# A change to a kernel

A Trainium2 kernel in raw Bass. Each change is traced through the code before it is run; then its result is given, and at the end why.

## The inputs

From the reference program:

~~~python
D_MODEL = 1024
BATCH = 1
SEQ = 256
DEPTH = 2
N_META = 16
N_MIXERS = 2
N_A_LAYERS = (DEPTH + 1) // 2
N_B_LAYERS = DEPTH // 2
DA_HEADS = 8
DA_HEAD_DIM = D_MODEL // (2 * DA_HEADS)
DA_V_DIM = 2 * DA_HEAD_DIM
Q_BLOCK = 128
SUBLN_EPS = 1e-5
RW_HEAD_DIM = 64
RW_HEADS = D_MODEL // RW_HEAD_DIM
RW_DECAY_LORA = 64
RW_AAA_LORA = 64
RW_GATE_LORA = 160
RW_N_MIX = 6
RW_LNX_EPS = 64e-5
D_FF = 2816
N_EXPERTS = 8
TOP_K = 2
D_FF_EXPERT = 3584
LN_EPS = 1e-5
DEEPNORM_ALPHA = (2.0 * DEPTH) ** 0.25
DEEPNORM_BETA = (8.0 * DEPTH) ** -0.25
N_EVEN = (DEPTH + 1) // 2
N_ODD = DEPTH // 2
MLA_HEADS = 8
MLA_Q_RANK = 384
MLA_KV_RANK = 256
MLA_NOPE = 64
MLA_ROPE = 32
MLA_V = 64
MLA_QK = MLA_NOPE + MLA_ROPE
RET_HEADS = 8
RET_DK = 64
RET_DV = 64
RET_CHUNK = 128
RET_DECAY_BASE = 5.0
GLA_HEADS = 4
GLA_DK = 128
GLA_DV = 256
GLA_GATE_RANK = 16
GLA_TAU = 16.0
GLA_CHUNK = 64
CONV_W = 3
ROPE_THETA = 10000.0
EPS = 1e-6
EVEN_OUT = MLA_HEADS * MLA_V + RET_HEADS * RET_DV
def setup_inputs(seed=0):
    out = dict(first_inputs(seed))
    for name, value in second_inputs(seed + 1).items():
        if name != "x":
            out[name + "_2"] = value
    return out
def setup_inputs(seed=0):
    import zlib
    import numpy as np
    out = dict(_drawn_inputs(seed))
    spreads = {}
    factors = {'attn_lam_k2': 5.596,
     'attn_subln_g': 2.674,
     'rw_k_k': 3.286,
     'rw_lnx_g': 3.473,
     'rw_lnx_b': 3.015,
     'mla_q_norm_2': 8.0,
     'mla_kv_norm_2': 8.0,
     'mla_q_head_norm_2': 8.0,
     'mla_k_head_norm_2': 8.0,
     'ret_out_norm_2': 18.808,
     'mix_norm_odd_2': 2.926,
     'gla_b_gate_fwd_2': 3.871,
     'gla_b_gate_bwd_2': 3.927,
     'gla_out_norm_2': 19.209,
     'ffn_conv_b_2': 13.97,
     'ffn_norm_2': 8.0}
    for name, (base, spread) in spreads.items():
        noise = np.random.default_rng([zlib.crc32(name.encode()), seed]).standard_normal(out[name].shape)
        drawn = base * np.exp(spread * noise) if base else spread * noise
        out[name] = __import__('jax').numpy.asarray(drawn.astype(out[name].dtype))
    for name, factor in factors.items():
        out[name] = (out[name] * factor).astype(out[name].dtype)
    return out
~~~

## The kernel

This version passes the check below. Parts that the changes do not touch are left out, as marked.

~~~python
import numpy as np
import concourse.bass as bass
from concourse import mybir
from contextlib import ExitStack, nullcontext
D, T0, T1, C = 1024, 272, 256, 56
FF, FE, NE = 2816, 3584, 8
ALPHA = float(4.0 ** 0.25)
LAM_INIT = 0.8 - 0.6 * float(np.exp(0.0))
BW = 3072
RING = 3
SLOTS = 2
PIECE = 1024
# ... lines 13 to 38 left out
    t += tiles_of("rw_o", g("rw_w_o", 0), 8, cuts(D, 128))
# ... lines 40 to 79 left out
def pack_stream(inp):
# ... lines 81 to 84 left out
    for b, w in blocks:
        dst = out[off:off + 128 * w].reshape(128, w)
        for (name, get, nk, c0, cw, pw), x in b:
            src = get(inp)[:, c0:c0 + cw]
# ... lines 89 to 134 left out
    at, out = 0, {}
# ... lines 136 to 140 left out
    at, n = columns(items)
# ... lines 142 to 206 left out
        self.sem, self.n, self.at = sem, 0, {}
    def on(self, *key):
        self.n += 1
        if key:
            assert self.at.setdefault(key, self.n) == self.n, key
        return self.sem, 1
    def mark(self, *key):
        assert self.at.setdefault(key, self.n) == self.n, key
    def now(self):
        return self.sem, self.n
# ... lines 217 to 222 left out
    def wait_ge(self, *events):
        for sem, v in events:
            if v > self.past.get(id(sem), 0):
                self.eng.wait_ge(sem, v)
                self.past[id(sem)] = v
# ... lines 228 to 243 left out
        self.at, self.gone = {}, {}
# ... lines 245 to 247 left out
    def take(self, key, n=1):
        b = self.turn
        if b % n or b + n > 8:
            b = -(-b // n) * n % 8
        self.turn = (b + n) % 8
        free = [ev for k in self.held[b:b + n] if k is not None for ev in self.gone.get(k, ())]
        self.held[b:b + n] = [key] * n
        self.at[key] = b
        return b, free
# ... lines 257 to 259 left out
def split_plan(blocks):
    flat = [(t, bi, x) for bi, (b, _) in enumerate(blocks) for t, x in b]
    high, low, slot, before = {}, {}, {}, {}
    at = {"next": 0, "piece": 0, "low": None, "ahead": True}
# ... lines 264 to 308 left out
def build(nc, x_d, ws_d, par_d, con_d, dis_d, scn_d, rel_d, ow_d, moe_d, pos_d, out_d):
    fp32, i32, u32, f32r = mybir.dt.float32, mybir.dt.int32, mybir.dt.uint32, mybir.dt.float32r
    ALU, ACT, AX = mybir.AluOpType, mybir.ActivationFunctionType, mybir.AxisListType
    MUL, ADD, SUB, MAXO = ALU.mult, ALU.add, ALU.subtract, ALU.max
    ctx = ExitStack()
    with ctx:
# ... lines 315 to 325 left out
        XW = AB + 112
        NL = 2 * SLOTS * BW + 4 * XW
        NA = (208 * 1024 - 512 - 4 * (RING * BW + np_ + nc_ + 16 + AB + NL)) // 4 // 16 * 16
        with ExitStack() as c:
            sh = [sb(f"sh{i}", [128, BW], f32r, c) for i in range(SLOTS)]
            sl = [sb(f"sl{i}", [128, BW], f32r, c) for i in range(SLOTS)]
            xh = [sb(f"xh{i}", [128, XW], f32r, c) for i in range(2)]
            xl = [sb(f"xl{i}", [128, XW], f32r, c) for i in range(2)]
# ... lines 334 to 342 left out
                    choice_t = sb("choice", [128, 4 * 256], f32r, c)
# ... lines 344 to 346 left out
        PS = ps_t[:, :, :]
# ... lines 348 to 360 left out
        def at(off, *shape):
            return cut(arena, off, *shape)
        def bc(v, *shape):
            return v.broadcast_to([v.shape[0], *shape])
        def f32(v):
            return v.bitcast(fp32)
        pe, dv, ac, po = (Signal(sem(f"s_{n}_done")) for n in ("pe", "dve", "act", "pool"))
# ... lines 368 to 372 left out
        s_out, s_fd, s_fp = sem("s_out"), sem("s_moe_low_dve"), sem("s_moe_low_pool")
        few_of = [Signal(sem(f"s_few_{n}")) for n in ("pe", "dve", "act", "pool")]
        many_of = [Signal(sem(f"s_many_{n}")) for n in ("pe", "dve", "act", "pool")]
        psum = Banks()
# ... lines 377 to 401 left out
                    e.tensor_tensor(sl[s][:, c], ring[:, bi % RING, c], f32(sh[s][:, c]), SUB).then_inc(*dv.on("low", bi, p))
# ... lines 403 to 407 left out
                    e.tensor_tensor(sl[s][:, c], ring[:, bi % RING, c], f32(sh[s][:, c]), SUB).then_inc(*po.on("low", bi, p))
# ... lines 409 to 431 left out
            e.tensor_tensor(x.l[:, k:k + n, :], src, f32(x.h[:, k:k + n, :]), SUB).then_inc(*dv.on("low", x.name, k))
# ... lines 433 to 436 left out
        def tr(e, out, in_):
            k = in_.shape[0]
            return e.transpose(out, in_, con("ident")[0:k, 0:k])
# ... lines 440 to 483 left out
        def layer_norm_dve(w, e, key, src, dst, small, T, g, x):
            b = psum[key, "mean"]
            for k in range(8):
                w.wait_ge(pe[key, "mean"], dv.now())
                e.tensor_tensor(src[:, k, :], src[:, k, :], PS[:, b, 0:T], SUB).then_inc(*dv.on(key, "centred", k))
# ... lines 489 to 496 left out
            for k in range(8):
                w.wait_ge(dv.now())
                e.scalar_tensor_tensor(out=src[:, k, :], in0=src[:, k, :], scalar=par(g)[:, k:k + 1], in1=small, op0=MUL, op1=MUL).then_inc(
# ... lines 500 to 502 left out
        def layer_norm_act(w, e, key, src, dst, tmp, small, bb, x, *free):
            for k in range(8):
                w.wait_ge(dv[key, "centred", k])
                e.activation(tmp[:, k, :], src[:, k, :], ACT.Square).then_inc(*ac.on(key, "square", k))
            w.wait_ge(dv[key, "eps"])
            e.activation(small, small, ACT.Sqrt).then_inc(*ac.on(key, "root"))
            for k in range(8):
                w.wait_ge(dv[key, "scaled", k])
                e.activation(dst[:, k, :], src[:, k, :], ACT.Identity, bias=par(bb)[:, k:k + 1]).then_inc(*ac.on(key, "out", k))
# ... lines 512 to 521 left out
        def rms_norm_act(w, e, key, src, dst, tmp, small, n, x, begin, free):
            for k in range(n):
                w.wait_ge(*begin)
                e.activation(tmp[:, k, :], src[:, k, :], ACT.Square).then_inc(*ac.on(key, "square", k))
# ... lines 526 to 532 left out
        def rms_norm_dve(w, e, key, src, dst, small, n, T, g, x, begin):
# ... lines 534 to 539 left out
            for k in range(n):
                w.wait_ge(dv.now())
                e.scalar_tensor_tensor(out=dst[:, k, :], in0=src[:, k, :], scalar=par(g)[:, k:k + 1], in1=small, op0=MUL, op1=MUL).then_inc(
# ... lines 543 to 551 left out
        X = cut(xt, 0, 8, T0)
# ... lines 553 to 614 left out
        def attention_dve(w, e):
# ... lines 616 to 643 left out
            e.tensor_tensor(lam[:, 4:5], lam[:, 3:4], lam[:, 2:3], SUB).then_inc(*dv.on())
# ... lines 645 to 766 left out
        def hidden(key, T):
# ... lines 768 to 774 left out
        def hidden_pool(w, e, H, f, src, ready):
            w.wait_ge(ready, ac["hidden", H.name, f])
            e.tensor_tensor(H.l[:, f, :], src, f32(H.h[:, f, :]), SUB).then_inc(*po.on("hidden", H.name, f))
# ... lines 778 to 787 left out
        def ffn_act(w, e):
            w.wait_ge(*bar("attention"))
            for n, i in enumerate(tiles["ffn_gu"]):
                f, s = n // 2, f_sg[n // 2 % 2]
                split_high(w, e, i)
                if n % 2 == 0:
                    w.wait_ge(pe["ffn_gu", n], *([po["hidden", "ffn", f - 2]] if f > 1 else []))
                    e.activation(s[:, 0, :], PS[:, psum["ffn_gu", n], 0:T0], ACT.Sigmoid).then_inc(*ac.on("ffn sigmoid", f))
                else:
                    w.wait_ge(dv["ffn product", f])
                    e.activation(H_ffn.h[:, f, :], s[:, 1, :], ACT.Copy).then_inc(*ac.on("hidden", "ffn", f))
# ... lines 799 to 802 left out
        def ffn_dve(w, e):
            for n, i in enumerate(tiles["ffn_gu"]):
                f, s, b = n // 2, f_sg[n // 2 % 2], psum["ffn_gu", n]
                split_low(w, e, i)
                if n % 2 == 0:
                    w.wait_ge(ac["ffn sigmoid", f], *([po["hidden", "ffn", f - 2]] if f > 1 else []))
                    e.tensor_tensor(s[:, 1, :], PS[:, b, 0:T0], s[:, 0, :], MUL).then_inc(*dv.on())
                else:
                    w.wait_ge(pe["ffn_gu", n], dv.now())
                    e.tensor_tensor(s[:, 1, :], s[:, 1, :], PS[:, b, 0:T0], MUL).then_inc(*dv.on("ffn product", f))
# ... lines 813 to 851 left out
        def project_dve(w, e):
            w.wait_ge(*bar("ffn"))
            e.tensor_scalar(DP[:, :, 0:1], X[:, :, 0:1], -1.0, None, MUL).then_inc(*dv.on())
            e.tensor_tensor(DP[:, :, 1:T0], X[:, :, 0:T0 - 1], X[:, :, 1:T0], SUB).then_inc(*dv.on())
# ... lines 856 to 894 left out
        def project_act(w, e):
            w.wait_ge(*bar("ffn"))
            def part(m, k):
                if 0 <= k:
                    w.wait_ge(dv["mixed", m, k], pe["after", mix_free[m]])
# ... lines 900 to 940 left out
        def project_pool(w, e):
            w.wait_ge(*bar("ffn"))
            e.tensor_scalar(DN[:, :, T0 - 1:T0], X[:, :, T0 - 1:T0], -1.0, None, MUL).then_inc(*po.on())
            e.tensor_tensor(DN[:, :, 0:T0 - 1], X[:, :, 1:T0], X[:, :, 0:T0 - 1], SUB).then_inc(*po.on("next difference"))
# ... lines 945 to 947 left out
            w.wait_ge(pe["after", "lg"])
# ... lines 949 to 1000 left out
        def scan_pe(w, e):
            w.wait_ge(*bar("project"), IN_SCN)
            def steps(n):
                d = dirs[n]
                for hf in range(2):
                    for name, src in (("w2", HW), ("a2", HA)):
                        for i in range(4):
# ... lines 1008 to 1010 left out
                            e.matmul(PS[:, b, 0:T0], sn(name)[64 * n:64 * n + 64, c:c + 128], src[64 * n:64 * n + 64, :], start=True, stop=True).then_inc(
# ... lines 1012 to 1015 left out
                for ci, c in enumerate(d.order):
# ... lines 1017 to 1081 left out
                    by, free = psum.take(("y", *u))
# ... lines 1083 to 1085 left out
                    if ci:
                        for i, p in HEADS:
                            e.matmul(PS[own(p), by, C * i:C * i + cn], d.S[own(p), i, :], d.AR[own(p), 1, i, cs], start=False, stop=False)
# ... lines 1089 to 1100 left out
                    for i, p in HEADS:
                        last = e.matmul(PS[own(p), by, C * i:C * i + cn], d.N[own(p, cn), i, :], d.G[own(p, cn), 0, i, C:C + cn], start=False, stop=i == 7)
# ... lines 1103 to 1170 left out
        def scan_dve(w, e):
            w.wait_ge(*bar("project"), IN_SCN, IN_PAR)
            e.tensor_scalar(ka_rest, par("k_a"), -1.0, 1.0, MUL, ADD).then_inc(*dv.on("k_a rest"))
            def steps(n):
                d = dirs[n]
                for hf in range(2):
# ... lines 1177 to 1188 left out
                    e.tensor_tensor(t1, A, t1, SUB).then_inc(*dv.on("shifted", n, hf))
# ... lines 1190 to 1290 left out
        def out_pe(w, e):
# ... lines 1292 to 1307 left out
            linear_pe(w, e, "rw_o", x_ro, T0)
            layer_norm_pe(w, e, "ln10", Rr, Kr, T0, dv["rw_o"])
            pe.mark("out")
        def out_act(w, e):
# ... lines 1312 to 1328 left out
            for i in tiles["rw_o"]:
# ... lines 1330 to 1332 left out
        def out_dve(w, e):
            w.wait_ge(*bar("scan"))
            split_low(w, e, "rwkv out")
            for j, k in staged(8, 5):
                y, va = Yb[:, k, :], VA[:, k, :]
                if j == 1:
                    w.wait_ge(pe["y mean", k])
                    e.tensor_tensor(y, y, PS[:, psum["y mean", k], 0:T0], SUB).then_inc(*dv.on("y centred", k))
# ... lines 1341 to 1366 left out
            for n, i in enumerate(tiles["rw_o"]):
                split_low(w, e, i)
                w.wait_ge(pe["rw_o", n])
                e.scalar_tensor_tensor(out=Rr[:, n, :], in0=X[:, n, :], scalar=ALPHA, in1=PS[:, psum["rw_o", n], 0:T0], op0=MUL, op1=ADD).then_inc(*dv.on())
                psum.gone["rw_o", n] = [dv.now()]
            dv.mark("rw_o")
            layer_norm_dve(w, e, "ln10", Rr, X, at(2 * AB, T0), T0, "ln_g10", None)
            dv.mark("out")
        def out_pool(w, e):
# ... lines 1376 to 1385 left out
            for i in tiles["rw_o"]:
                split_low_pool(w, e, i)
            po.mark("out")
        T = T1
        XA = 8 * T
        Xm = X[:, :, 16:T0]
        SP2 = [(0, 128), (128, 128)]
        NF = FE // 128
        NU = NE * NF
        moe_ar = arena_of["moe"]
        mc, nm = columns(moe_consts())
        moe_o = 0
        def take(*shape):
            nonlocal moe_o
            v = cut(moe_ar, moe_o, *shape)
            moe_o += int(np.prod(shape))
            return v
        m_con = take(nm)
        iota, before, ones = (m_con[:, mc[n][0]:mc[n][0] + 128] for n in ("iota", "lt", "ones"))
# ... lines 1405 to 1411 stand in the diff
        OE = [v[:, :] for v in kept_parts]
        gate_of = [take(1) for _ in range(2)]
        sg_few = [take(3, 128) for _ in range(2)]
        moe_o = moe_rest
        NH = 3
# ... lines 1417 to 1422 stand in the diff
        i_router = tiles["router"][0]
        blk0 = flat[tiles["moe"][0]][1]
        def raw(u):
            return ring[:, (blk0 + u) % RING, :]
        def gate_up(u):
            return [v[u % 3][:, 0:2048].rearrange("p (k c) -> p k c", k=8) for v in (sh, sl)]
        def down_of(u):
            return [v[u % 3][:, 2048:3072] for v in (sh, sl)]
        def down_few(u):
            return [v[u % 4][:, 2048:3072] for v in (sh, sl)] if u % 4 < 3 else [v[:, :] for v in down3]
        def by_token(v, j):
            return v[j][:, 1024:2048]
        def scatter_banks(x, j):
            return 0 if x == NE - 1 and j else 6
# ... lines 1437 to 1439 left out
        def gathered(e):
            return [v[e % 2][:, 0:1024].rearrange("p (k t) -> p k t", k=8) for v in (xh, xl)]
        def routed(e):
            return [v[e % 2][:, 0:1024].rearrange("p (a b) -> p a b", a=2) for v in (xh, xl)]
        def router_pe(w, e):
# ... lines 1445 to 1447 left out
            for j in range(2):
                b, free = psum.take(("logits", j))
                w.wait_ge(*free, loaded(bi))
                for k in range(8):
                    last = e.matmul(PS[:, b, 0:8], Xm[:, k, 128 * j:128 * j + 128], wv[:, k, :], start=k == 0, stop=k == 7)
                last.then_inc(*pe.on("logits", j))
            b, free = psum.take(("places",))
            w.wait_ge(*free, IN_MOE, dv["gates"])
            e.matmul(PS[:, b, 0:8], before, s8[:, 0, :], start=True, stop=True)
            e.matmul(PS[:, b, 8:16], ones, s8[:, 0, :], start=True, stop=False)
# ... lines 1458 to 1464 stand in the diff
                w.wait_ge(pe["logits", j])
                e.tensor_tensor(lg[:, j, :], PS[:, psum["logits", j], 0:8], par("b_router"), ADD).then_inc(*dv.on())
                psum.gone["logits", j] = [dv.now()]
            w.wait_ge(dv.now())
            e.tensor_reduce(s1[:, 0:2], lg, AX.X, MAXO).then_inc(*dv.on())
            w.wait_ge(dv.now())
            e.tensor_tensor(lg, lg, bc(s1[:, 0:2, None], 2, 8), SUB).then_inc(*dv.on("logits less max"))
            w.wait_ge(ac["router exp"])
            e.tensor_reduce(s1[:, 0:2], lg, AX.X, ADD).then_inc(*dv.on())
            w.wait_ge(dv.now())
            e.reciprocal(s1[:, 2:4], s1[:, 0:2]).then_inc(*dv.on())
            w.wait_ge(dv.now())
            e.tensor_tensor(lg, lg, bc(s1[:, 2:4, None], 2, 8), MUL).then_inc(*dv.on())
            w.wait_ge(dv.now())
            for j in range(2):
# ... lines 1480 to 1482 left out
                e.tensor_tensor(g2[:, j], pj, pe_, ALU.is_equal).then_inc(*dv.on())
                w.wait_ge(dv.now(), IN_CON)
                e.tensor_tensor(g2[:, j], g2[:, j], con("before").rearrange("p (e j) -> p e j", e=8), MUL).then_inc(*dv.on())
# ... lines 1486 to 1488 left out
            e.tensor_reduce(s8, gq, AX.X, ADD).then_inc(*dv.on())
            w.wait_ge(dv.now())
            e.tensor_scalar(s8, s8, 2.0, None, ALU.is_lt).then_inc(*dv.on())
            w.wait_ge(dv.now())
            e.tensor_tensor(gt, s8, lg, MUL).then_inc(*dv.on())
            w.wait_ge(dv.now())
            e.tensor_reduce(s1[:, 0:2], gt, AX.X, ADD).then_inc(*dv.on())
            w.wait_ge(dv.now())
            e.reciprocal(s1[:, 2:4], s1[:, 0:2]).then_inc(*dv.on())
            w.wait_ge(dv.now())
            e.tensor_tensor(gt, gt, bc(s1[:, 2:4, None], 2, 8), MUL).then_inc(*dv.on("gates"))
            w.wait_ge(pe["places"])
# ... lines 1501 to 1509 stand in the diff
            e.activation(lg, lg, ACT.Exp).then_inc(*ac.on("router exp"))
# ... lines 1511 to 1516 stand in the diff
            e.dma_start(m_con, moe_d).then_inc(s_in["moe"], 16)
# ... lines 1518 to 1557 stand in the diff
                wh, wl = down_few(u)
                w.wait_ge(vf["hidden", u], (s_fp, u + 1), *([vf["kept", x - 1]] if x and f == 0 else []))
                for n in range(2):
                    q = slice(512 * n, 512 * n + 512)
                    last = mm3(e, PS[:, 4 + n, :], H_moe.h[:, u % 3, 0:128], H_moe.l[:, u % 3, 0:128], wh[:, q], wl[:, q], f == 0, f == NF - 1)
                last.then_inc(*pf.on("down", u))
            def scatter(x, j):
                b = scatter_banks(x, j)
                w.wait_ge(vf["kept", x], af["choice turned", x])
                if b == 6:
                    w.wait_ge(vf["scattered", x, 0] if j else vf["x low", x + 1] if x + 1 < NE else vf["scattered", x - 1, 1])
                for n in range(2):
                    q = slice(512 * n, 512 * n + 512)
# ... lines 1571 to 1578 stand in the diff
                    up(u, 0)
                if 0 < u <= NU:
# ... lines 1581 to 1601 stand in the diff
                e.activation(gate_of[x % 2], PS[:, 3, 256:257], ACT.Copy).then_inc(*af.on("choice turned", x))
            def gather(x):
                w.wait_ge(pf["gathered", x], *([pf["up", NF * (x - 1) - 1, 1]] if x > 1 else []))
                e.activation(routed(x)[0], PS[:, 6:8, :], ACT.Copy).then_inc(*af.on("x high", x))
            def high(u, i):
                if u < NU:
                    a, z = SLICES[i]
                    if i < 2:
                        out, free = sh[u % 3][:, a:z], [pf["up", u - 3, 1]] if u > 2 else []
                    else:
                        out, free = down_few(u)[0], [pf["down", u - 4]] if u > 3 else []
                    w.wait_ge(loaded_moe(u, i), *free)
                    e.activation(out, raw(u)[:, a:z], ACT.Copy).then_inc(*af.on("high", u, i))
# ... lines 1615 to 1627 stand in the diff
                        *af.on("hidden", u - 1))
                high(u + 1, 1)
                if u < NU:
# ... lines 1631 to 1647 stand in the diff
                w.wait_ge(af["x high", x])
                e.tensor_tensor(l, PS[:, 6:8, :], f32(h), SUB).then_inc(*vf.on("x low", x))
# ... lines 1650 to 1657 stand in the diff
                e.scalar_tensor_tensor(out=v[1], in0=PS[:, 4:6, :], scalar=gate_of[x % 2], in1=f32(v[0]), op0=MUL, op1=SUB).then_inc(*vf.on("kept", x))
            def scatter(x, j):
                b = scatter_banks(x, j)
                y = YA[:, j, :].rearrange("p (n c) -> p n c", n=2)
                w.wait_ge(pf["scattered", x, j])
                if x == 0:
# ... lines 1664 to 1675 stand in the diff
                if x and f == 2:
                    kept(x - 1)
                if u:
                    w.wait_ge(af["hidden", u - 1])
                    e.tensor_tensor(H_moe.l[:, (u - 1) % 3, 0:128], PS[:, 2, 128 * ((u - 1) % 2):128 * ((u - 1) % 2) + 128],
                                    f32(H_moe.h[:, (u - 1) % 3, 0:128]), SUB).then_inc(*vf.on("hidden", u - 1))
                low(u + 1, 1)
                if u < NU:
                    s, b = sg_few[u % 2], u % 2
                    w.wait_ge(af["sigmoid", u])
# ... lines 1686 to 1706 stand in the diff
            def up(u):
                b = u % 4
                wh, wl = gate_up(u)
                w.wait_ge((s_fd, 2 * u + 2), *([vm["product", u - 4]] if u > 3 else []))
                for g in range(2):
                    c = slice(128 * g, 128 * g + 128)
                    for k in range(8):
                        if u == 0:
                            w.wait_ge(vm["x low", k - k % 2])
                        last = mm3(e, PS[:, b, T * g:T * g + T], wh[:, k, c], wl[:, k, c], xm_h[:, k, :], xm_l[:, k, :], k == 0, k == 7)
                last.then_inc(*pm.on("up", u))
            def down(u):
# ... lines 1719 to 1721 left out
                w.wait_ge(om["hidden", u], (s_fp, u + 1), *([vm["summed", x - 1]] if x and f == 0 else []))
# ... lines 1723 to 1728 left out
            for u in range(NU + 1):
                if u < NU:
# ... lines 1731 to 1733 left out
        def many_act(w, e):
            xm_h = xh[0][:, 0:XA].rearrange("p (k t) -> p k t", k=8)
            for k in range(0, 8, 2):
                e.activation(xm_h[:, k:k + 2, :], Xm[:, k:k + 2, :], ACT.Copy).then_inc(*am.on("x high", k))
            def block(u):
                for i, (a, z) in enumerate(SLICES):
                    if u < NU:
                        w.wait_ge(loaded_moe(u, i), *([pm["down", u - 3]] if u > 2 else []))
                        e.activation(sh[u % 3][:, a:z], raw(u)[:, a:z], ACT.Copy).then_inc(*am.on("high", u, i))
            for u in range(NU):
                block(u + 1)
                w.wait_ge(pm["up", u], *([vm["product", u - 2]] if u > 1 else []))
                e.activation(sg_many[u % 2][:, 0, :], PS[:, u % 4, 0:T], ACT.Sigmoid).then_inc(*am.on("sigmoid", u))
                w.wait_ge(vm["product", u], *([pm["down", u - NH]] if u >= NH else []))
                e.activation(H_moe.h[:, u % NH, :], hf_many[u % NH], ACT.Copy).then_inc(*am.on("hidden", u))
        def many_dve(w, e):
            xm_h, xm_l = (v[0][:, 0:XA].rearrange("p (k t) -> p k t", k=8) for v in (xh, xl))
            for k in range(0, 8, 2):
                w.wait_ge(am["x high", k])
                e.tensor_tensor(xm_l[:, k:k + 2, :], Xm[:, k:k + 2, :], f32(xm_h[:, k:k + 2, :]), SUB).then_inc(*vm.on("x low", k))
            def block(u):
                for i, (a, z) in enumerate(SLICES[0:2]):
                    if u < NU:
                        w.wait_ge(am["high", u, i], (s_fd, 2))
                        e.tensor_tensor(sl[u % 3][:, a:z], raw(u)[:, a:z], f32(sh[u % 3][:, a:z]), SUB).then_inc(s_fd, 1)
            for u in range(NU + 1):
                block(u + 1)
                if u < NU:
# ... lines 1762 to 1764 left out
                    w.wait_ge(vm.now(), *([om["hidden", u - NH]] if u >= NH else []))
                    e.tensor_tensor(hf_many[u % NH], PS[:, b, T:2 * T], s[:, 1, :], MUL).then_inc(*vm.on("product", u))
                if u and u % NF == 0:
                    x = u // NF - 1
                    w.wait_ge(pm["down", u - 1], vm.now())
                    for j in range(2):
                        y = YA[:, j, :].rearrange("p (n c) -> p n c", n=2)
                        src, g = PS[:, 4 + 2 * j:6 + 2 * j, :], gt[:, j, x:x + 1]
                        if x == 0:
                            e.tensor_scalar(y, src, g, None, MUL).then_inc(*vm.on())
                        else:
                            e.scalar_tensor_tensor(out=y, in0=src, scalar=g, in1=y, op0=MUL, op1=ADD).then_inc(*vm.on())
                    vm.mark("summed", x)
        def many_pool(w, e):
            def block(u):
                a, z = SLICES[2]
                if u < NU:
                    w.wait_ge(am["high", u, 2])
                    e.tensor_tensor(sl[u % 3][:, a:z], raw(u)[:, a:z], f32(sh[u % 3][:, a:z]), SUB).then_inc(s_fp, 1)
            for u in range(NU):
                block(u + 1)
                w.wait_ge(am["hidden", u])
                e.tensor_tensor(H_moe.l[:, u % NH, :], hf_many[u % NH], f32(H_moe.h[:, u % NH, :]), SUB).then_inc(*om.on("hidden", u))
# ... lines 1788 to 1801 left out
        def moe_end_pe(w, e):
            w.wait_ge(*bar("experts"))
            for d in range(8):
                b, free = psum.take(("summed", d))
                w.wait_ge(*free)
                for j in range(2):
                    last = tr(e, PS[:, b, 128 * j:128 * j + 128], YA[:, j, 128 * d:128 * d + 128])
# ... lines 1809 to 1811 left out
        def moe_end_dve(w, e):
            w.wait_ge(*bar("experts"))
            split_low(w, e, "after moe")
            for d in range(8):
                w.wait_ge(pe["summed", d])
                e.scalar_tensor_tensor(out=R_moe[:, d, :], in0=Xm[:, d, :], scalar=ALPHA, in1=PS[:, psum["summed", d], 0:T], op0=MUL, op1=ADD).then_inc(*dv.on())
# ... lines 1818 to 1822 left out
        def moe_end_act(w, e):
            w.wait_ge(*bar("experts"))
            split_high(w, e, "after moe")
            layer_norm_act(w, e, "ln11", R_moe, X2, tmp_moe, small_moe, "ln_b11", None)
            ac.mark("moe")
        def moe_end_pool(w, e):
            w.wait_ge(*bar("experts"))
            split_low_pool(w, e, "after moe")
# ... lines 1831 to 1876 left out
        def rope(w, e, s, w4, v, h, hlf, j):
# ... lines 1878 to 1885 left out
            e.tensor_tensor(x1, p[0], p[1], SUB).then_inc(*s.on())
            e.tensor_tensor(x2, p[2], p[3], ADD).then_inc(*s.on())
        def even_pe(w, e):
# ... lines 1889 to 1898 left out
            for a, M in enumerate((QM, KM)):
                for j in range(2):
                    for q in range(2):
                        b, free = psum.take(("mla turned", a, j, q))
                        w.wait_ge(*free)
                        for h in range(4):
                            last = tr(e, PS[0:96, b, 128 * h:128 * h + 128], M[:, j, 4 * q + h, :])
                        last.then_inc(*pe.on("mla turned", a, j, q))
            for j in range(2):
                for q in range(2):
                    b, free = psum.take(("ret turned", j, q))
                    w.wait_ge(*free)
                    for h in range(4):
                        last = tr(e, PS[:, b, 128 * h:128 * h + 128], RQK[:, j, 512 * q + 128 * h:512 * q + 128 * h + 128])
# ... lines 1913 to 1919 left out
            def mturn(h):
                b, free = psum.take(("mla p", h))
                w.wait_ge(*free, dv["mla weighed", h])
                for j in range(2):
                    for k in range(2):
                        last = tr(e, PS[:, b, 256 * k + 128 * j:256 * k + 128 * j + 128], e_P[h % 3][:, j, 128 * k:128 * k + 128])
# ... lines 1926 to 1960 left out
        def even_act(w, e):
# ... lines 1962 to 2013 left out
            def mrest(h):
# ... lines 2015 to 2021 left out
                if h % 2:
                    w.wait_ge(ac.now(), pe["after", "e_g"])
# ... lines 2024 to 2059 left out
        def even_dve(w, e):
            w.wait_ge(*bar("moe"), IN_POS, IN_CON, IN_PAR)
            for i in range(2):
# ... lines 2063 to 2072 left out
                e.tensor_tensor(l, l, d, SUB).then_inc(*dv.on())
            e.tensor_copy(posf[:, 0:2], pos_t[:, 0:2]).then_inc(*dv.on())
            for i, (hlf, ph) in enumerate((a, b) for a in (16, 32) for b in (0.0, 0.25)):
# ... lines 2076 to 2084 left out
                e.tensor_scalar(n_, n_, 12582912.0, None, SUB).then_inc(*dv.on())
# ... lines 2086 to 2217 left out
        def conv(n_):
# ... lines 2219 to 2238 left out
            def conv_act(w, e):
                w.wait_ge(*bar(before_it))
                rms_norm_act(w, e, f"n_ffn{n_}", X2, c_hn, c_tmp, small, 8, x, (), ())
                def finish(f):
                    w.wait_ge(dv[stage, "product", f])
                    e.activation(H.h[:, f, :], cv[f % 2], ACT.Copy).then_inc(*ac.on("hidden", stage, f))
# ... lines 2245 to 2262 left out
            def conv_dve(w, e):
# ... lines 2264 to 2269 left out
                def finish(f):
# ... lines 2271 to 2274 left out
                    e.tensor_tensor(cv[s], cv[s], ub[s], MUL).then_inc(*dv.on(stage, "product", f))
                for n, i in enumerate(tiles[up]):
# ... lines 2277 to 2282 left out
                    w.wait_ge(ac[stage, "up", f], *([po["hidden", stage, f - 2]] if f > 1 else []))
# ... lines 2284 to 2396 left out
        def odd_act(w, e):
# ... lines 2398 to 2409 left out
            for n, i in enumerate(tiles["o_a"]):
# ... lines 2411 to 2415 left out
                e.activation(x_lr.h[0:16, n, :], ga[0:16, n, :], ACT.Copy).then_inc(*ac.on("high", "low rank", n))
# ... lines 2417 to 2456 left out
        def odd_dve(w, e):
# ... lines 2458 to 2466 left out
            for n, i in enumerate(tiles["o_a"]):
                split_low(w, e, i)
                w.wait_ge(ac["high", "low rank", n])
                e.tensor_tensor(x_lr.l[0:16, n, :], ga[0:16, n, :], f32(x_lr.h[0:16, n, :]), SUB).then_inc(*dv.on("low", "low rank", n))
            split_low(w, e, tiles["gg"][0])
            for n in range(2):
# ... lines 2473 to 2478 left out
                e.scalar_tensor_tensor(out=LA[n], in0=LA[n], scalar=0.0, in1=ab, op0=ALU.min, op1=SUB).then_inc(*dv.on())
# ... lines 2480 to 2492 left out
            for n in range(2):
# ... lines 2494 to 2507 left out
                e.tensor_tensor(c4(Ex), bc(bl, 16, 64), c4(Bc), SUB).then_inc(*dv.on("gla exponent 1", n))
# ... lines 2509 to 2512 left out
                e.tensor_tensor(c4(Bc), c4(Bc), bc(mid[:, :, None], 16, 64), SUB).then_inc(*dv.on("gla exponent 2", n))
# ... lines 2514 to 2522 left out
            for ci in range(4):
                for n in range(2):
                    c = ci if n == 0 else 3 - ci
                    S, lst = Ss[n], lsts[n]
                    src = PS[:, psum["gla out", n, ci], :].rearrange("p (k t) -> p k t", k=8)
                    dst = OG[:, :, 64 * c:64 * c + 64]
                    w.wait_ge(pe["gla", n, ci], dv.now())
                    if ci < 2:
                        e.tensor_copy(dst, src).then_inc(*dv.on())
                    else:
                        e.tensor_tensor(dst, dst, src, ADD).then_inc(*dv.on())
# ... lines 2534 to 2625 left out
        def sp_program(w, e):
            e.dma_start(xt[:, :].rearrange("p (n t) -> p n t", n=8), x_d).then_inc(s_in["x"], 16)
            off = 0
            for bi, (b, n) in enumerate(blocks):
# ... lines 2630 to 2638 left out
                src = ws_d[off:off + 128 * n].rearrange("(p w) -> p w", p=128)
                freed = old >= 0 and blocks[old][0][0][0][0] == "moe"
                u = bi - blk0
                if b[0][0][0] == "moe":
                    if freed:
                        w.wait_ge((s_fd, 2 * (u - RING) + 2))
# ... lines 2645 to 2707 left out
~~~

## The check

Each version is built for the chip and then run in the instruction-level simulator with its race detector on. The run must end, and the outputs must be finite and agree with the reference within bounds. A version can fail by a data race, a semaphore race, a deadlock, NaN or inf, wrong values, a read of memory that it has not written, or a refusal by the build. The simulator fills memory that was never written with NaN and refuses most reads of bytes that still belong to an earlier tile.

## Change 1, to the kernel above

~~~diff
--- before.py
+++ after.py
@@ -1405,7 +1405,7 @@
         YA = take(2, 1024)
         lg, gt, s8 = take(2, 8), take(2, 8), take(2, 8)
         gq, g2 = take(2, 8, 8), take(2, 8, 8)
-        s1, m_pos = take(8), take(24)
+        s1, m_pos, m_place = take(8), take(24), take(2, 8)
         moe_rest = moe_o
         sel = [choice_t[:, 256 * i:256 * i + 256].rearrange("p (j t) -> p j t", j=2) for i in range(2)]
         GT = [choice_t[:, 256 * i:256 * i + 256] for i in (2, 3)]
@@ -1417,6 +1417,8 @@
         hf_many = [take(T) for _ in range(NH)]
         sg_many = [take(2, T) for _ in range(2)]
         moe_o = moe_rest
+        place = m_place
+        XT = at(2 * 3 * T1, 2, 1024)
         R_moe, tmp_moe, small_moe = at(0, 8, T), at(XA, 8, T), at(2 * XA, T)
         H_moe = Hidden("moe", T)
         SLICES = ((0, 1024), (1024, 2048), (2048, 3072))
@@ -1458,7 +1460,26 @@
             e.matmul(PS[:, b, 8:16], before, s8[:, 1, :], start=False, stop=True)
             e.matmul(PS[:, b, 16:24], ones, s8[:, 0, :], start=True, stop=False)
             e.matmul(PS[:, b, 16:24], ones, s8[:, 1, :], start=False, stop=True).then_inc(*pe.on("places"))
+            for j in range(2):
+                b, free = psum.take(("by token", j), 2)
+                w.wait_ge(*free)
+                for d in range(8):
+                    last = tr(e, PS[:, b + d // 4, 128 * (d % 4):128 * (d % 4) + 128], Xm[:, d, 128 * j:128 * j + 128])
+                last.then_inc(*pe.on("by token", j))
+            b, free = psum.take(("gathered",), 2)
+            w.wait_ge(*free, dv["chosen"], po["by token", 1])
+            gather_pe(e, b, 0).then_inc(*pe.on("gathered"))
             pe.mark("router")
+        def gather_pe(e, b, x):
+            for d in range(8):
+                for j in range(2):
+                    for v in (xh, xl):
+                        last = e.matmul(PS[:, b + d // 4, 128 * (d % 4):128 * (d % 4) + 128], by_token(v, j)[:, 128 * d:128 * d + 128],
+                                        sel[x % 2][:, j, :], start=j == 0 and v is xh, stop=j == 1 and v is xl)
+            return last
+        def choose_dve(w, e, s, x):
+            for j in range(2):
+                e.tensor_scalar(sel[x % 2][:, j, :], iota, place[:, j, x:x + 1], None, ALU.is_equal).then_inc(*s.on())
         def router_dve(w, e):
             w.wait_ge(*bar("out"))
             for j in range(2):
@@ -1501,9 +1522,18 @@
             e.tensor_copy(m_pos, PS[:, psum["places"], 0:24]).then_inc(*dv.on())
             psum.gone["places",] = [dv.now()]
             w.wait_ge(dv.now())
+            e.scalar_tensor_tensor(out=place, in0=m_pos[:, 0:16].rearrange("p (j e) -> p j e", j=2), scalar=1.0, in1=s8, op0=ADD, op1=MUL).then_inc(*dv.on())
             e.tensor_reduce(s1[:, 4:5], m_pos[:, 16:24], AX.X, MAXO).then_inc(*dv.on())
             w.wait_ge(dv.now())
+            e.tensor_scalar(place, place, -1.0, None, ADD).then_inc(*dv.on())
+            w.wait_ge(dv.now())
+            choose_dve(w, e, dv, 0)
+            dv.mark("chosen")
             e.tensor_scalar(flag_t[:, :], s1[:, 4:5], 128.0, None, ALU.is_le).then_inc(*dv.on())
+            b = psum["gathered",]
+            w.wait_ge(ac["gathered high"])
+            e.tensor_tensor(routed(0)[1], PS[:, b:b + 2, :], f32(routed(0)[0]), SUB).then_inc(*dv.on("gathered low"))
+            psum.gone["gathered",] = [dv.now()]
             dv.mark("router")
         def router_act(w, e):
             w.wait_ge(dv["logits less max"])
@@ -1511,6 +1541,14 @@
             for i, (a, z) in enumerate(SLICES):
                 w.wait_ge(loaded_moe(0, i), pe["block", flat[tiles["rw_o"][-1]][1]])
                 e.activation(sh[0][:, a:z], raw(0)[:, a:z], ACT.Copy).then_inc(*ac.on("moe high", i))
+            for j in range(2):
+                src = PS[:, psum["by token", j]:psum["by token", j] + 2, :]
+                w.wait_ge(pe["by token", j], pe["after", "rw_o"])
+                e.activation(by_token(xh, j).rearrange("p (n c) -> p n c", n=2), src, ACT.Copy).then_inc(*ac.on())
+                e.activation(XT[:, j, :].rearrange("p (n c) -> p n c", n=2), src, ACT.Copy).then_inc(*ac.on("by token", j))
+                psum.gone["by token", j] = [ac.now()]
+            w.wait_ge(pe["gathered"])
+            e.activation(routed(0)[0], PS[:, psum["gathered",]:psum["gathered",] + 2, :], ACT.Copy).then_inc(*ac.on("gathered high"))
             ac.mark("router")
         def router_pool(w, e):
             w.wait_ge(*bar("out"))
@@ -1518,40 +1556,32 @@
             for i, (a, z) in enumerate(SLICES):
                 w.wait_ge(ac["moe high", i])
                 e.tensor_tensor(sl[0][:, a:z], raw(0)[:, a:z], f32(sh[0][:, a:z]), SUB).then_inc(s_fp if i == 2 else s_fd, 1)
+            for j in range(2):
+                w.wait_ge(ac["by token", j])
+                e.tensor_tensor(by_token(xl, j), XT[:, j, :], f32(by_token(xh, j)), SUB).then_inc(*po.on("by token", j))
             po.mark("router")
         pf, vf, af, of = few_of
         def few_pe(w, e):
-            for j in range(2):
-                for q in range(2):
-                    for d in range(4):
-                        last = tr(e, PS[:, 2 * j + q, 128 * d:128 * d + 128], Xm[:, 4 * q + d, 128 * j:128 * j + 128])
-                last.then_inc(*pf.on("x turned", j))
             def choose(x):
-                w.wait_ge(vf["chosen", x], *([af["choice turned", x - 1]] if x else [vf["x turned", 1]]))
+                w.wait_ge(*([vf["chosen", x], af["choice turned", x - 1]] if x else []))
                 for j in range(2):
                     tr(e, PS[:, 3, 128 * j:128 * j + 128], f32(sel[x % 2][:, j, :]))
                 for j in range(2):
                     last = e.matmul(PS[:, 3, 256:257], f32(sel[x % 2][:, j, :]), gt[:, j, x:x + 1], start=j == 0, stop=j == 1)
                 last.then_inc(*pf.on("choice turned", x))
             def gather(x):
-                w.wait_ge(vf["x turned", 1], vf["chosen", x], *([vf["x low", x - 1]] if x else []),
-                          *([vf["scattered", x - 2, 1]] if x > 1 else []))
-                for d in range(8):
-                    for j in range(2):
-                        for v in (xh, xl):
-                            last = e.matmul(PS[:, 6 + d // 4, 128 * (d % 4):128 * (d % 4) + 128], by_token(v, j)[:, 128 * d:128 * d + 128],
-                                            sel[x % 2][:, j, :], start=j == 0 and v is xh, stop=j == 1 and v is xl)
-                last.then_inc(*pf.on("gathered", x))
+                w.wait_ge(vf["chosen", x], *([vf["x low", x - 1], vf["scattered", x - 2, 1]] if x > 1 else []))
+                gather_pe(e, 6, x).then_inc(*pf.on("gathered", x))
             def up(u, half):
                 wh, wl = gate_up(u)
                 b, x = u % 2, u // NF
                 h, l = gathered(x)
-                w.wait_ge((s_fd, 2 * u + half + 1), vf["x low", x], vf["product", u - 2] if u > 1 else vf["x turned", 0])
+                w.wait_ge((s_fd, 2 * u + half + 1), *([vf["x low", x]] if x else []), *([vf["product", u - 2]] if u > 1 else []))
                 for k in range(4 * half, 4 * half + 4):
                     last = mm3(e, PS[:, b, 0:256], h[:, k, :], l[:, k, :], wh[:, k, :], wl[:, k, :], k == 0, k == 7)
                 last.then_inc(*pf.on("up", u, half))
             def turn(u):
-                w.wait_ge(vf["product", u], vf["hidden", u - 2] if u > 1 else vf["x turned", 1])
+                w.wait_ge(vf["product", u], *([vf["hidden", u - 2]] if u > 1 else []))
                 tr(e, PS[:, 2, 128 * (u % 2):128 * (u % 2) + 128], sg_few[u % 2][:, 2, :]).then_inc(*pf.on("turned", u))
             def down(u):
                 x, f = divmod(u, NF)
@@ -1571,8 +1601,6 @@
                     for k, v in enumerate(OE):
                         last = e.matmul(PS[:, b + n, :], GT[x % 2][:, 128 * j:128 * j + 128], v[:, q], start=k == 0, stop=k == 1)
                 last.then_inc(*pf.on("scattered", x, j))
-            choose(0)
-            gather(0)
             for u in range(NU + 2):
                 x, f = divmod(u, NF)
                 if u < NU:
@@ -1581,21 +1609,18 @@
                     turn(u - 1)
                 if u < NU:
                     up(u, 1)
+                if x + 1 < NE and f == 2:
+                    gather(x + 1)
                 if u > 1:
                     down(u - 2)
                 if u < NU:
-                    if x and f in (3, 6):
-                        scatter(x - 1, int(f == 6))
-                    if x + 1 < NE and f == 10:
-                        choose(x + 1)
-                    if x + 1 < NE and f == 13:
-                        gather(x + 1)
+                    if x and f in (5, 8):
+                        scatter(x - 1, int(f == 8))
+                    if f == 12:
+                        choose(x)
             for j in range(2):
                 scatter(NE - 1, j)
         def few_act(w, e):
-            for j in range(2):
-                w.wait_ge(pf["x turned", j])
-                e.activation(by_token(xh, j).rearrange("p (n c) -> p n c", n=2), PS[:, 2 * j:2 * j + 2, :], ACT.Copy).then_inc(*af.on("x turned", j))
             def choose(x):
                 w.wait_ge(pf["choice turned", x], *([pf["scattered", x - 2, 1]] if x > 1 else []))
                 e.activation(GT[x % 2], PS[:, 3, 0:256], ACT.Copy).then_inc(*af.on())
@@ -1615,13 +1640,11 @@
             def kept(x):
                 w.wait_ge(pf["down", NF * (x + 1) - 1], af["choice turned", x], *([pf["scattered", x - 1, 1]] if x else []))
                 e.activation(OE[0].rearrange("p (n c) -> p n c", n=2), PS[:, 4:6, :], ACT.Identity, scale=gate_of[x % 2]).then_inc(*af.on("kept", x))
-            choose(0)
-            gather(0)
             for u in range(NU + 1):
                 x, f = divmod(u, NF)
-                high(u + 1, 0)
                 if x and f == 2:
                     kept(x - 1)
+                high(u + 1, 0)
                 if u:
                     w.wait_ge(pf["turned", u - 1], *([pf["down", u - 4]] if u > 3 else []))
                     e.activation(H_moe.h[:, (u - 1) % 3, 0:128], PS[:, 2, 128 * ((u - 1) % 2):128 * ((u - 1) % 2) + 128], ACT.Copy).then_inc(
@@ -1631,17 +1654,15 @@
                     w.wait_ge(pf["up", u, 1], *([vf["product", u - 2]] if u > 1 else []))
                     e.activation(sg_few[u % 2][:, 0, :], PS[:, u % 2, 0:128], ACT.Sigmoid).then_inc(*af.on("sigmoid", u))
                 high(u + 1, 2)
-                if x + 1 < NE and f == 11:
-                    choose(x + 1)
-                if x + 1 < NE and f == 14:
+                if x + 1 < NE and f == 3:
                     gather(x + 1)
+                if x < NE and f == 13:
+                    choose(x)
             kept(NE - 1)
         def few_dve(w, e):
             def choose(x):
-                w.wait_ge(*([pf["gathered", x - 2], pf["choice turned", x - 2]] if x > 1 else []))
-                for j in range(2):
-                    last = e.tensor_scalar(sel[x % 2][:, j, :], iota, m_pos[:, 8 * j + x:8 * j + x + 1], s8[:, j, x:x + 1], ALU.is_equal, MUL)
-                    last.then_inc(*vf.on())
+                w.wait_ge(*([pf["choice turned", x - 2]] if x > 1 else []))
+                choose_dve(w, e, vf, x)
                 vf.mark("chosen", x)
             def gather(x):
                 h, l = routed(x)
@@ -1650,8 +1671,9 @@
             def low(u, i):
                 if u < NU:
                     a, z = SLICES[i]
-                    w.wait_ge(af["high", u, i], (s_fd, 2))
-                    e.tensor_tensor(sl[u % 3][:, a:z], raw(u)[:, a:z], f32(sh[u % 3][:, a:z]), SUB).then_inc(s_fd, 1)
+                    h, l = (v[u % 3][:, a:z] for v in (sh, sl)) if i < 2 else down_few(u)
+                    w.wait_ge(af["high", u, i], (s_fd, 2), (s_fp, 1))
+                    e.tensor_tensor(l, raw(u)[:, a:z], f32(h), SUB).then_inc(s_fd if i < 2 else s_fp, 1)
             def kept(x):
                 w.wait_ge(af["kept", x])
                 v = [t.rearrange("p (n c) -> p n c", n=2) for t in OE]
@@ -1664,12 +1686,7 @@
                     e.tensor_copy(y, PS[:, b:b + 2, :]).then_inc(*vf.on("scattered", x, j))
                 else:
                     e.tensor_tensor(y, y, PS[:, b:b + 2, :], ADD).then_inc(*vf.on("scattered", x, j))
-            choose(0)
-            for j in range(2):
-                w.wait_ge(af["x turned", j])
-                e.tensor_tensor(by_token(xl, j).rearrange("p (n c) -> p n c", n=2), PS[:, 2 * j:2 * j + 2, :],
-                                f32(by_token(xh, j)).rearrange("p (n c) -> p n c", n=2), SUB).then_inc(*vf.on("x turned", j))
-            gather(0)
+            choose(1)
             for u in range(NU + 1):
                 x, f = divmod(u, NF)
                 low(u + 1, 0)
@@ -1686,21 +1703,18 @@
                     e.tensor_tensor(s[:, 1, :], PS[:, b, 0:128], s[:, 0, :], MUL).then_inc(*vf.on())
                     w.wait_ge(vf.now(), *([pf["turned", u - 2]] if u > 1 else []))
                     e.tensor_tensor(s[:, 2, :], PS[:, b, 128:256], s[:, 1, :], MUL).then_inc(*vf.on("product", u))
-                if x and f in (4, 7) and u < NU:
-                    scatter(x - 1, int(f == 7))
-                if x + 1 < NE and f == 8:
-                    choose(x + 1)
-                if x + 1 < NE and f == 15:
+                low(u + 1, 2)
+                if x + 1 < NE and f == 3:
                     gather(x + 1)
+                if x and f in (6, 9) and u < NU:
+                    scatter(x - 1, int(f == 9))
+                if x + 2 < NE and f == 22:
+                    choose(x + 2)
             kept(NE - 1)
             for j in range(2):
                 scatter(NE - 1, j)
         def few_pool(w, e):
-            for u in range(1, NU):
-                a, z = SLICES[2]
-                h, l = down_few(u)
-                w.wait_ge(af["high", u, 2])
-                e.tensor_tensor(l, raw(u)[:, a:z], f32(h), SUB).then_inc(s_fp, 1)
+            pass
         pm, vm, am, om = many_of
         def many_pe(w, e):
             xm_h, xm_l = (v[0][:, 0:XA].rearrange("p (k t) -> p k t", k=8) for v in (xh, xl))
~~~

### Trace

**Step 1. Inventory, in the diff's order.**
- Line 1408: `m_place = take(2, 8)` adds 16 words to the moe arena.
- Line 1420: `place = m_place`, and `XT = at(1536, 2, 1024)`, arena words 1536 to 3584.
- router_pe: 16 transposes into the banks of `("by token", j)`, then `gather_pe(e, b, 0)` into `("gathered",)`. `gather_pe` and `choose_dve` are new helpers.
- router_dve: computes `place`, writes `sel[0]`, marks "chosen", and writes the low half of `routed(0)`.
- router_act: copies "by token" to `xh` and to `XT`, then writes "gathered high".
- router_pool: `by_token(xl, j)` from `XT`.
- few_pe: "x turned" goes, as do `choose(0)` and `gather(0)` before the loop. `gather(x + 1)` moves from f == 13 to f == 2, scatter from f 3/6 to 5/8, and choose from `choose(x + 1)` at f 10 to `choose(x)` at f 12.
- few_act: gather at f 3, choose at f 13, and `high(u + 1, 0)` moves behind kept.
- few_dve: `low(u + 1, 2)` now raises `s_fp`, gather at f 3, scatter at f 6/9, `choose(x + 2)` at f 22.
- few_pool becomes empty.

**Step 2. Place and sel[0].** Is the arithmetic equal to the old form? `place = (m_pos + 1) * s8 - 1` gives the position for a chosen token and -1 otherwise. Comparison with `iota` gives the old 0/1 values, provided `iota` has no -1. `m_pos` is followed by `w.wait_ge(dv.now())`, as is each `place` write. `iota` arrives by DMA. DVE has waited for `pe["places"]`, and PE waited for `IN_MOE` before it. All operands are SBUF. Sound.

**Step 3. Router PSUM banks.** Taking start bank 0 as an example: logits 0, logits 1 and places take 0, 1, 2. The first pair rounds 3 up to 4 and takes 4-5, the next takes 6-7, and "gathered" takes 0-1, whose gone events are the DVE logits reads. Another start bank may land on a "by token" pair, and `psum.gone["by token", j] = [ac.now()]` covers that through `free`. DVE reads the gathered banks only after `ac["gathered high"]`, so ACT and DVE do not share a bank in time.

**Step 4. Router SBUF.** Could `x_ro` still be read when `xh` is overwritten? ACT waits `pe["after", "rw_o"]` first. Pool writes `xl` after `ac["by token", j]`, so it inherits that order. PE gathers after `dv["chosen"]` and `po["by token", 1]`. Pool's new instructions touch `XT`, `xh`, `xl` only, never PSUM. `XT` lies inside the range that `R_moe` and `tmp_moe` use later. ACT comes to it after `dv["logits less max"]`, which stands behind `bar("out")`. The definition of `arena_of` is left out, so the distance from `YA` is not checked further.

**Step 5. Router cycle?** ACT by token needs PE by token, which needs places, then `dv["gates"]`, then `ac["router exp"]`, which precedes it on ACT. Pool needs `ac["moe high", i]`, earlier on ACT. PE gathered needs DVE chosen and Pool. ACT gathered high follows, then DVE gathered low. There is no cycle.

**Step 6. s_fp with two writers.** Pool raises it once in router_pool. DVE's `low(u, 2)` waits `(s_fp, 1)` before its first increment. `down(u)` waits `(s_fp, u + 1)`, and blocks 1, 2, ... are raised in DVE order. `down_few(u)[0]` reuse is ordered by ACT's wait on `pf["down", u - 4]`, which DVE inherits through `af["high", u, 2]`. Count and order agree.

**Step 7. Removed waits.** "x turned" guarded banks 0 to 3 and by_token inside the few branch. That work now ends before the router marks. `up(0, 0)` waits `(s_fd, 1)`, raised by Pool in the router. `gathered(0)` was written in the router by ACT and DVE. The barrier lines between router and few are left out; the old few_pe began writing bank 0 with no wait of its own, so it relied on the same point.

**Step 8. The moved gather, expert by expert.** NF = 28. The new text is:
`w.wait_ge(vf["chosen", x], *([vf["x low", x - 1], vf["scattered", x - 2, 1]] if x > 1 else []))`.
- Trip u = 2 (x = 0, f = 2): `gather(1)` waits `vf["chosen", 1]` only, raised by `choose(1)` before the DVE loop. It proceeds.
- Trip u = 30 (x = 1, f = 2): `gather(2)` waits `vf["chosen", 2]`, raised at u = 22. It waits `vf["x low", 1]`, raised at u = 3. It also waits `vf["scattered", 0, 1]`.

Who raises the last? DVE `scatter(0, 1)`, called under `if x and f in (6, 9)` at f = 9, so u = 37, and only after `w.wait_ge(pf["scattered", x, j])`. PE raises `pf["scattered", 0, 1]` in `scatter(x - 1, int(f == 8))` at x = 1, f = 8, so u = 36. That is later in the same PE program than the wait at u = 30.

**Step 9. Can anything release it?** The key ("scattered", 0, 1) has one place of issue in few_dve for x = 0. The final `scatter(NE - 1, j)` is expert 7. `vf` is a counting semaphore, so other DVE increments could raise the count only if DVE ran on past u = 37. DVE `gather(2)` at u = 31 waits `af["x high", 2]`, which ACT issues after `pf["gathered", 2]`, the blocked matmul. DVE stops there too, and it would in any case lack `pf["up", ...]` for later units. The old order had scatter at f 6 and gather at f 13, so the same event was already past. Now PE waits for an event that depends on its own later instruction. This is a cycle.

**Step 10. Is the few branch taken?** `flag_t` is the test of the largest expert load against 128. With 256 tokens and two experts each, the mean load is 64, so the few branch is the likely one. Its exact counts cannot be read from the page. The many branch has no change of its own and would avoid the cycle at run time.

**Step 11. Remaining places.** Bank 6: `scatter(x - 1, 0)` at f = 5 follows `gather(x + 1)` and names only `vf["x low", x]`. Is the newer read covered? `turn(u - 1)` at f = 5 waits the product of f = 4, later on DVE than x low at f = 3, so it is. `gate_of[x % 2]`: ACT's choose waits `pf["scattered", x - 2, 1]`, which follows `vf["kept", x - 2]`. `sel[x % 2]`: `choose(x + 2)` at f = 22 waits `pf["choice turned", x]` from f = 12, behind the gather of x on PE.

**Step 12. Weighing.** The router additions hold together. The wait of `gather(2)` on `vf["scattered", 0, 1]` at u = 30, against the PE scatter at u = 36, is certain on every schedule of the few branch. The forecast is a hang there. A pass would need an input that takes the many branch.

Verdict before the run: it deadlocks (chance of passing: 4 in 100).

### Result

The version deadlocked.

~~~text
DeadlockException: Deadlock detected!
simulate(): machine quiescent with 45 timeline(s) still parked — deadlock:
  core 0 I-38970: parked on SemWait { wait: SyncWait { sync_type: semaphore, id: 127, ant_name: Some("s_few_act"), wait_mode: sem_ge_imm, wait_value: Some(160), wait_reg: None }, receive_overhead_ns: 7 }
  core 0 I-46797: parked on SemWait { wait: SyncWait { sync_type: semaphore, id: 125, ant_name: Some("s_few_pe"), wait_mode: sem_ge_imm, wait_value: Some(126), wait_reg: None }, receive_overhead_ns: 8 }
  core 0 I-53314: parked on SemWait { wait: SyncWait { sync_type: semaphore, id: 100, ant_name: Some("s_pe_done"), wait_mode: sem_ge_imm, wait_value: Some(514), wait_reg: None }, receive_overhead_ns: 8 }
  core 0 I-54024: parked on SemWait { wait: SyncWait { sync_type: semaphore, id: 123, ant_name: Some("s_moe_low_dve"), wait_mode: sem_ge_imm, wait_value: Some(66), wait_reg: None }, receive_overhead_ns: 0 }
  core 0 I-9634: parked on SemWait { wait: SyncWait { sync_type: semaphore, id: 126, ant_name: Some("s_few_dve"), wait_mode: sem_ge_imm, wait_value: Some(122), wait_reg: None }, receive_overhead_ns: 29 }
[cut]
~~~

## Trying a fix

Steps 8 and 9 found this cycle. By recount, `s_few_dve` 122 is `vf["scattered", 0, 1]`, PE's wait in `gather(2)`; 126 and 160 are ACT and DVE stalled at u = 31. The moved gather follows the scatter of x - 3, so its wait must name that one.

~~~diff
--- before.py
+++ after.py
@@ -1571,5 +1571,5 @@
                 last.then_inc(*pf.on("choice turned", x))
             def gather(x):
-                w.wait_ge(vf["chosen", x], *([vf["x low", x - 1], vf["scattered", x - 2, 1]] if x > 1 else []))
+                w.wait_ge(vf["chosen", x], *([vf["x low", x - 1]] if x > 1 else []), *([vf["scattered", x - 3, 1]] if x > 2 else []))
                 gather_pe(e, 6, x).then_inc(*pf.on("gathered", x))
             def up(u, half):
~~~

Each `gather(x)` now waits for the last read of banks 6 and 7 that stands before it: DVE reads the scatter of x - 3 at f = 9 of expert x - 2. `gather(2)` keeps the wait on "x low" 1. The later `scatter` is covered by the product wait in `turn`. The remaining risk is a race hidden by the hang, in the router hand-over or in left-out lines on the ring's reuse. Chance of passing: 85 in 100.

The patched version passed the check.

The run confirms that the few branch now ends without deadlock or race on this input; the patched version was not run on a chip. The patch cures the fault and gives up no part of the change. Putting PE's `gather(x + 1)` behind the scatters would break the cycle only if the ACT and DVE parts of the gather, now at f = 3, moved back with it, and it would give up part or all of the earlier gather. "Each `gather(x)` now waits" is too wide: `gather(1)` waits for "chosen" alone, with no earlier read of these banks in the few branch.

## Why change 1 failed

A wait for at least a count must not stand ahead of an instruction of its own engine without which that count cannot be reached. Before the change, the gather at f == 13 followed the scatter at f == 6, which kept the wait safe. The printed code and the message show this cycle. A chip would hang too: the Trainium skill lists an unsatisfiable set of semaphore waits as a cause (not run).

The trace in hindsight. The forecast before the run was right; steps 8 and 9 decided it.

Step 9 has one false detail. It says of DVE's wait for `af["x high", 2]` at u = 31: "DVE stops there too". DVE stops earlier in that trip, at `w.wait_ge(af["hidden", u - 1])`. ACT cannot give that event, because it waits for ("turned", 30). The cycle is unaffected.

Step 3 also has a false detail. It says that from another start bank "gathered" may land on a "by token" pair. `take` hands out the three pairs one after another, and eight banks hold four pairs, so "gathered" never gets one of them. The bank order is sound either way.

The result settles step 10: parked `s_few_*` waits show that the few branch ran. Step 4 left the distance from `YA` open, on left-out lines. The deadlocked run did not settle it, but the patched version keeps that layout and passed the check.

To carry over. When a software-pipelined loop moves one stage ahead of another, recheck each cross-iteration wait of the moved stage: find the trip in which the same engine issues what feeds the event, and see that it comes before the wait. The iteration distance, here x - 2 against x - 3, has to follow the new order.
